# A change to a kernel

A Trainium2 kernel in raw Bass. Each change is traced through the code before it is run; then its result is given, and at the end why.

## The inputs

From the reference program:

~~~python
D_MODEL = 1024
BATCH = 1
SEQ = 1024
DEPTH = 1
DEC_BATCH = 8
DEC_SEQ = 8
PAST_LEN = 1024
PAGE_SIZE = 128
M_HEADS = 4
M_DQK = 128
M_DV = D_MODEL // M_HEADS
M_CHUNK = 64
A_HEADS = 16
A_KV = 4
A_HD = D_MODEL // A_HEADS
A_GROUP = A_HEADS // A_KV
WINDOW = 128
WIN_CACHE = min(WINDOW, PAST_LEN)
D_FF = 4 * D_MODEL
EPS = 1e-6
F_BIAS = 3.0
_SIZES = (M_HEADS * M_DQK, M_HEADS * M_DQK, M_HEADS * M_DV, M_HEADS * M_DV, M_HEADS, M_HEADS,
          A_HEADS * A_HD, A_KV * A_HD, A_KV * A_HD, D_MODEL, D_MODEL)
D_IN = 2 * M_HEADS * M_DQK + 2 * M_HEADS * M_DV + 2 * M_HEADS + A_HEADS * A_HD + 2 * A_KV * A_HD + 2 * D_MODEL
kernel_name = 'hybrid_mlstm_swa_sink_decoder_step'
_drawn_inputs = setup_inputs
def setup_inputs(seed: int = 0) -> dict:
    key = jax.random.key(seed)
    ks = jax.random.split(key, 20)
    nrm = lambda k, shape, scale: jax.random.normal(k, shape, jnp.float32) * scale
    b_i = nrm(ks[9], (DEPTH, M_HEADS), 0.1)
    b_f = F_BIAS + nrm(ks[10], (DEPTH, M_HEADS), 0.5)
    return {
        'x_prompt': nrm(ks[0], (BATCH, SEQ, D_MODEL), 1.0),
        'x_sample': nrm(ks[1], (DEC_BATCH, DEC_SEQ, D_MODEL), 1.0),
        'state_C': nrm(ks[2], (DEPTH, DEC_BATCH, M_HEADS, M_DQK, M_DV), 0.3),
        'state_n': nrm(ks[3], (DEPTH, DEC_BATCH, M_HEADS, M_DQK), 1.0),
        'state_m': jax.random.uniform(ks[4], (DEPTH, DEC_BATCH, M_HEADS), jnp.float32, -1.0, 1.0),
        'cache_k': nrm(ks[5], (DEPTH, DEC_BATCH, WIN_CACHE, A_KV, A_HD), 1.0),
        'cache_v': nrm(ks[6], (DEPTH, DEC_BATCH, WIN_CACHE, A_KV, A_HD), 1.0),
        'norm_attn': 1.0 + nrm(ks[7], (DEPTH, D_MODEL), 0.02),
        'w_in': nrm(ks[8], (DEPTH, D_MODEL, D_IN), D_MODEL ** -0.5),
        'b_gate': jnp.concatenate([b_i, b_f], axis=-1),
        'mlstm_norm': 1.0 + nrm(ks[11], (DEPTH, M_HEADS * M_DV), 0.02),
        'sinks': nrm(ks[12], (DEPTH, A_HEADS), 0.5),
        'w_out': nrm(ks[13], (DEPTH, D_MODEL, D_MODEL), D_MODEL ** -0.5),
        'norm_mlp': 1.0 + nrm(ks[14], (DEPTH, D_MODEL), 0.02),
        'w_up': nrm(ks[15], (DEPTH, D_MODEL, D_FF), D_MODEL ** -0.5),
        'w_down': nrm(ks[16], (DEPTH, D_FF, D_MODEL), D_FF ** -0.5),
        'norm_final': 1.0 + nrm(ks[17], (D_MODEL,), 0.02),
    }
def setup_inputs(seed=0):
    import zlib
    import numpy as np
    out = dict(_drawn_inputs(seed))
    spreads = {}
    factors = {'mlstm_norm': 21.572, 'sinks': 200.0, 'norm_mlp': 9.047, 'norm_final': 23.528}
    for name, (base, spread) in spreads.items():
        noise = np.random.default_rng([zlib.crc32(name.encode()), seed]).standard_normal(out[name].shape)
        drawn = base * np.exp(spread * noise) if base else spread * noise
        out[name] = __import__('jax').numpy.asarray(drawn.astype(out[name].dtype))
    for name, factor in factors.items():
        out[name] = (out[name] * factor).astype(out[name].dtype)
    return out
~~~

## The kernel

This version passes the check below. Parts that the changes do not touch are left out, as marked.

~~~python
from contextlib import ExitStack
import concourse.bass as bass
# ... lines 3 to 8 stand in the diff
D = 1024
SEQ = 1024
NSEQ = 8
DSEQ = 8
T = SEQ + NSEQ * DSEQ
NT = (T + P - 1) // P
KT = D // P
MH = 4
# ... lines 17 to 19 left out
HD = 64
NKV = 4
GRP = 4
# ... lines 23 to 25 left out
BIG = 1e30
C_MQ = 0
C_MK = C_MQ + MH * DK
C_MV = C_MK + MH * DK
C_MO = C_MV + MH * DV
C_GATE = C_MO + MH * DV
C_AQ = C_GATE + 2 * MH
C_AK = C_AQ + D
C_AV = C_AK + NKV * HD
C_GA = C_AV + NKV * HD
C_GB = C_GA + D
WCOLS = 256
BLK = KT * (WCOLS + 8)
CHUNKS = [(0, 384), (384, 384), (768, 320)]
QK_SCALE = float(DK) ** -0.5
ATT_SCALE = float(HD) ** -0.5
NG = FF // WCOLS
def rows_of(i):
    return P if i < NT - 1 else T - P * (NT - 1)
# ... lines 45 to 52 left out
BLOCKS = block_list()
NPROJ = len(BLOCKS) - 4
# ... lines 55 to 57 left out
FIRST_UNIT = [sum(n_units(x) for x in range(b)) for b in range(NPROJ + 1)]
PROJ_UNITS = FIRST_UNIT[NPROJ]
OUT_UNITS = 4 * NT
B_MLP = len(BLOCKS)
RING = 3
# ... lines 63 to 73 left out
def spread(units, slots):
    n, out, at = sum(slots), [], 0
    for k in range(len(slots)):
        upto = -(-len(units) * sum(slots[:k + 1]) // n)
        out.append(units[at:upto])
        at = upto
# ... lines 80 to 86 left out
def ml_fills(units, first):
    parts = spread(units, [first] + [n for x in SLOTS for n in x])
    out, at = [], 1
# ... lines 90 to 99 left out
def samples_before(s):
    p, x = divmod(s, NT)
    return p + (x > SAMPLE_AT)
def pairs_in(x):
    return {SAMPLE_AT: (0, 1)}.get(x, (x - SAMPLE_AT + 1,) if x > SAMPLE_AT else ())
PAIRS = NSEQ
def pairs_before(s):
    p, x = divmod(s, NT)
    return p * PAIRS + sum(len(pairs_in(y)) for y in range(x))
# ... lines 109 to 114 stand in the diff
        for _u in range(n_units(_b)):
            GATES[_b, _u] = len(GATES)
def layer_kernel(nc, x_prompt, x_sample, state_C, state_n, state_m, cache_k, cache_v, norm_attn, w_in, b_gate,
                 mlstm_norm, sinks, w_out, norm_mlp, w_up, w_down, norm_final,
# ... lines 119 to 132 left out
    with ctx:
# ... lines 134 to 138 left out
        def sem(name):
            return ctx.enter_context(nc.semaphore(name))
        bank = [ctx.enter_context(nc.psum_tensor(f"bank{n}", [P, 512], F32)) for n in range(8)]
        ident = sb("ident", [P, P])
# ... lines 143 to 155 left out
        sink_b = sb("sink_b", [P, 16])
# ... lines 157 to 164 left out
        with s:
# ... lines 166 to 182 left out
            with ExitStack() as s2:
                a2 = scope_alloc(s2)
# ... lines 185 to 194 left out
            row_f = a("row_f", [MH, T])
            row_t = a("row_t", [MH, T])
            row_b = a("row_b", [MH, T])
            row_m = a("row_m", [MH, T])
            row_x = a("row_x", [MH, T])
            row_r = a("row_r", [MH, T])
            q4 = a("q4", [P, T])
        vaug = (vaug0, vaug1)
        with ExitStack() as s:
# ... lines 204 to 216 stand in the diff
                a2 = scope_alloc(s2)
                kc = a2("kc", [P, 2, NKV * HD])
                vc = a2("vc", [P, 2, NKV * HD])
                kcT = a2("kcT", [P, 2, 2, P])
                sprob = a2("sprob", [P, 2, 192])
                spT = a2("spT", [P, 2, P])
                o2 = a2("o2", [P, P])
                qsmp = a2("qsmp", [P, 2, NSEQ, GRP, DSEQ])
# ... lines 225 to 241 left out
        consts = sem("consts")
# ... lines 243 to 249 left out
        free_a = sem("free_a")
# ... lines 251 to 290 left out
        cin_out = [sem(f"cin_out{n}") for n in range(2)]
        pc_out = sem("pc_out")
        at_s = sem("at_s")
        at_m = sem("at_m")
# ... lines 295 to 300 stand in the diff
        at_o = sem("at_o")
        kc_in = [sem(f"kc_in{n}") for n in range(2)]
        vc_in = [sem(f"vc_in{n}") for n in range(2)]
        mask_made = sem("mask_made")
# ... lines 305 to 353 left out
        def cols(i):
            return slice(i * P, i * P + rows_of(i))
        def done_before(b):
            if b < NPROJ:
                return gemm_a, FIRST_UNIT[b + 1]
            return gemm_v, NT * (b - NPROJ + 1)
        S_PER = NT
        AQ_BLOCKS = (12, 14)
        GB_BLOCKS = (24, 25)
        def out_ring(m):
# ... lines 364 to 369 stand in the diff
        @block.sync
        def _(sp):
            def load_block(b):
                kind = BLOCKS[b][0]
                if b >= 2:
                    sp.wait_ge(*done_before(b - 2))
                r = raw[:, b % 2, 0:KT * WCOLS].rearrange("p (k c) -> p k c", k=KT)
# ... lines 377 to 381 left out
                elif kind in ("v", "mk", "mq", "av", "ak"):
                    c0 = {"v": C_MV, "mk": C_MK, "mq": C_MQ, "av": C_AV, "ak": C_AK}[kind]
                    c0 += WCOLS * (BLOCKS[b][1] if len(BLOCKS[b]) > 1 else 0)
                    sp.dma_start(r, w_in_k[:, :, c0:c0 + WCOLS]).then_inc(raw_in[b % 2], 16)
                elif kind == "out":
                    cq = BLOCKS[b][1]
                    src = w_out[0].rearrange("(p h g c) n -> h p c g n", p=2, h=2, g=GRP)
                    for h in range(2):
                        for p in range(2):
                            sp.dma_start(r[64 * h:64 * h + 64, GRP * p:GRP * p + GRP, :],
                                         src[h, p, :, :, cq * WCOLS:(cq + 1) * WCOLS]).then_inc(raw_in[b % 2], 16)
                else:
                    c0 = {"aq": C_AQ, "mo": C_MO, "ga": C_GA, "gb": C_GB}[kind]
                    _, p, gg = BLOCKS[b]
                    for h in range(2):
                        for g in range(2):
                            at = c0 + (2 * p + h) * 256 + (2 * gg + g) * HD
                            sp.dma_start(r[:, :, (2 * g + h) * HD:(2 * g + h + 1) * HD],
                                         w_in_k[:, :, at:at + HD]).then_inc(raw_in[b % 2], 16)
            def small(dst, src):
                sp.dma_start(dst, src, allow_slow_non_contiguous=True).then_inc(const_in, 16)
# ... lines 403 to 440 left out
            def load_bc(s):
# ... lines 442 to 445 left out
                for q in range(2):
                    sp.dma_start(bc[:, s % 2, 2 * q:2 * q + 2, 0:rows_of(i)],
                                 gate_rows[q, 2 * p:2 * p + 2, cols(i)].unsqueeze(0)
                                 .broadcast_to([P, 2, rows_of(i)])).then_inc(bc_in[s % 2], 16)
# ... lines 450 to 505 left out
            def sampled(fills):
# ... lines 507 to 530 left out
                sp.dma_start(p_v[0, 0].rearrange("t h d -> t (h d)"), avn[:, NT - 2, :]).then_inc(out_dma, 16)
                for s in range(NSEQ):
                    at = slice(s * DSEQ, (s + 1) * DSEQ)
                    sp.dma_start(s_k[0, s, WIN - DSEQ:].rearrange("t h d -> t (h d)"),
                                 kout[at, 1, :]).then_inc(out_dma, 16)
                    sp.dma_start(s_v[0, s, WIN - DSEQ:].rearrange("t h d -> t (h d)"),
                                 avn[at, NT - 1, :]).then_inc(out_dma, 16)
# ... lines 538 to 556 left out
            def up_dma(g, slot):
                sp.dma_start(raw[:, slot, 0:KT * WCOLS].rearrange("p (k c) -> p k c", k=KT),
                             w_up_k[:, :, bass.ds(g * WCOLS, WCOLS)]).then_inc(raw_in[slot], 16)
# ... lines 560 to 566 left out
            sp.wait_ge(gemm_a, PROJ_UNITS + UP_UNITS)
            dn_dma(0)
            with sp.Fori(2, NG) as g:
                sp.wait_ge(gemm_a, g * UP_UNITS + PROJ_UNITS)
# ... lines 571 to 575 left out
            sp.wait_ge(gemm_a, PROJ_UNITS + UP_UNITS * NG)
# ... lines 577 to 588 left out
        def _(pe):
            def tr(out, in_, rows):
                return nc.tensor.transpose(out, in_, ident[0:rows, 0:rows])
            def norm_transposes(t, src):
# ... lines 593 to 595 left out
                for h in range(2):
# ... lines 597 to 599 left out
                    for k in range(4):
                        last = tr(bank[4 + n % 4][:, k * P:k * P + rows],
                                  src[0:rows, i % 2, (4 * h + k) * P:(4 * h + k + 1) * P], rows)
                    last.then_inc(norm_tp, 1)
# ... lines 604 to 611 stand in the diff
                    (w, x), k = PASSES[step // KT], step % KT
                    if u == 0 and step == 2 * KT:
# ... lines 614 to 626 stand in the diff
                pe.wait_ge(free_a, NT)
                def part(b, at, tiles, c):
                    for x, i in enumerate(tiles):
                        last = tr(bank[b][0:MH, at + x * P:at + x * P + rows_of(i)],
                                  gnat[0:rows_of(i), i, c:c + MH], rows_of(i))
                    return last
                pe.wait_ge(norm_lo, 2 * NT)
                part(4, 0, range(0, 4), 0).then_inc(gate_tp, 1)
                part(5, 0, range(4, 8), 0).then_inc(gate_tp, 1)
                part(6, 0, [8], 0)
                part(6, 64, [8], MH).then_inc(gate_tp, 1)
                part(7, 0, range(0, 4), MH).then_inc(gate_tp, 1)
                pe.wait_ge(gate_ev, 1)
                part(4, 0, range(4, 8), MH).then_inc(gate_tp, 1)
# ... lines 641 to 726 left out
            def mlstm(p):
                pe.wait_ge(free_a, FIRST_UNIT[4 * p + 4])
# ... lines 729 to 735 left out
                for x in range(NT):
# ... lines 737 to 749 left out
                        ml_pair(s, pairs[1])
                        fill(slots[x][2])
                    if x + 1 < NT:
                        ml_scores(s + 1)
# ... lines 754 to 780 stand in the diff
                if pair == NB:
# ... lines 782 to 797 stand in the diff
                pe.wait_ge(kc_in[b % 2], 16 * (b // 2 + 1))
                if b >= 1:
                    pe.wait_ge(sk_e, b)
                for p in range(2):
                    last = tr(bank[3][:, p * P:(p + 1) * P], kc[:, b % 2, p * P:(p + 1) * P], P)
                last.then_inc(sk_t, 1)
            def ss_scores(b):
# ... lines 805 to 807 left out
                    pe.wait_ge(ss_m, b)
                for kv in range(NKV):
                    p, half = divmod(kv, 2)
                    at = slice(64 * half, 64 * half + 64)
# ... lines 812 to 818 stand in the diff
                if b >= 1:
                    pe.wait_ge(ss_te, b)
                tr(bank[5][:, 0:P], sprob[:, b % 2, 0:P], P)
                tr(bank[5][0:64, P:2 * P], sprob[:, b % 2, P:192], P).then_inc(ss_t, 1)
            def ss_values(b):
# ... lines 824 to 828 left out
                nc.tensor.matmul(bank[6][:, 0:256], spT[0:64, 1, :], avn[0:64, NT - 1, :], start=False,
                                 stop=True).then_inc(ss_v, 1)
            def ss_outputs(b):
                pe.wait_ge(ss_o2, b + 1)
                if b >= 1:
# ... lines 834 to 849 stand in the diff
                        fill(fills[n + 1])
                        at_transposes(u)
                    if n % 2:
# ... lines 853 to 862 stand in the diff
                pe.wait_ge(at_o, NB)
                ss_keys(0)
                ss_scores(0)
                pe.wait_ge(ko_e, 2)
# ... lines 867 to 878 left out
            def attention():
                pe.wait_ge(ml_te, 2 * S_PER)
                pe.wait_ge(ml_sc, 2 * PAIRS)
                pe.wait_ge(consts, 4)
# ... lines 883 to 888 left out
            pe.wait_ge(consts, 1)
# ... lines 890 to 923 left out
            def up_unit(g, u, slot, hslot):
                tile, (c0, cn) = u // 3, CHUNKS[u % 3]
                n = hslot * UP_UNITS + u
                pe.wait_ge(free_a, g * UP_UNITS + (PROJ_UNITS + u - 3))
# ... lines 928 to 939 left out
            def down(g, wait_b, slot, hslot):
                pe.wait_ge(w_lo_done, wait_b)
                pe.wait_ge(lo_done, g * UP_UNITS + UP_UNITS)
                for n, i in enumerate(DN_ORDER):
                    if i == NT - 1:
                        passes, at = ((w_hi, hid_hi), (w_lo, hid_hi)), slice(SEQ, SEQ + P)
                    else:
                        passes, at = ((w_hi, hid_hi), (w_hi, hid_lo), (w_lo, hid_hi)), cols(i)
# ... lines 948 to 983 left out
        def _(act):
            chain = [0]
            def link(ins):
                chain[0] += 1
                ins.then_inc(act_chain, 1)
                act.wait_ge(act_chain, chain[0])
            def split(b, half=None):
                act.wait_ge(raw_in[b % 2], RAW_AT[b])
                at = part_cols(b, half)
                nc.scalar.activation(w_hi[:, b % 2, at], raw[:, b % 2, at], ACT.Copy)\
                    .then_inc(w_hi_half if half == 0 else w_hi_done, 1)
            def square(t, src, to):
# ... lines 996 to 998 left out
                ins = nc.scalar.activation(to[0:rows, :], src, ACT.Square,
                                           accum_out=stat[0:rows, t // NT, t % NT:t % NT + 1])
                ins.then_inc(norm_sq, 1)
            def round_x(t):
                i = t % NT
                for h in range(2):
                    n = 2 * t + h
                    act.wait_ge(norm_tp, n + 1)
                    if t >= NT and h == 0:
                        act.wait_ge(gemm_v, 3 * NT + i + 1)
                    nc.scalar.activation(xT_hi[:, 4 * h:4 * h + 4, cols(i)], half_view(4 + n % 4, rows_of(i)),
                                         ACT.Copy).then_inc(norm_hi, 1)
# ... lines 1011 to 1017 stand in the diff
                    off = 8 if b == 0 else 0
                    if b == 0:
                        nc.scalar.activation(gnat[0:r, u, :], src[0:r, 0:8], ACT.Copy)
                    if b == 4 and u == 0:
# ... lines 1022 to 1024 left out
                    nc.scalar.activation(dst, src[0:r, off:off + DV], ACT.Copy).then_inc(free_a, 1)
                elif kind == "av":
# ... lines 1027 to 1030 left out
                    nc.scalar.activation(avn[0:r, u, :], src[0:r, 0:WCOLS], ACT.Copy).then_inc(free_a, 1)
                elif kind == "ak":
                    tile, (c0, cn) = u // 3, CHUNKS[u % 3]
                    if u == 0:
                        act.wait_ge(cin_out[0], 64)
# ... lines 1036 to 1045 stand in the diff
                        j = BLOCKS[b][1] * GRP + 2 * BLOCKS[b][2] + tile
                        dst = aqT[:, j, c0:c0 + cn]
                    else:
                        dst = (mk if kind == "mk" else mq)(BLOCKS[b][1], tile, slice(c0, c0 + cn))
                    nc.scalar.activation(dst, src[:, 0:cn], ACT.Copy,
                                         scale=QK_SCALE if kind == "mq" else 1.0).then_inc(free_a, 1)
                else:
                    c0, cn = CHUNKS[u % 3]
# ... lines 1054 to 1056 left out
                    nc.scalar.activation(sig[:, m % 2, 0:cn], src[:, 0:cn], ACT.Tanh, scale=0.5).then_inc(free_a, 1)
            def gate_rows_act():
                act.wait_ge(const_in, 16 * 9)
                def row(dst, at, n, b, c, bias, wait):
                    act.wait_ge(gate_tp, wait)
                    return nc.scalar.activation(dst[:, at:at + n], bank[b][0:MH, c:c + n], ACT.Identity,
                                                bias=bias[:, :])
# ... lines 1064 to 1072 left out
                nc.scalar.activation(row_t[:, :], row_t[:, :], ACT.Ln, bias=1.0).then_inc(gate_ln, 1)
            def gate_exps():
                act.wait_ge(gate_arg, 1)
                nc.scalar.activation(row_t[:, :], row_t[:, :], ACT.Exp).then_inc(gate_exp, 1)
                nc.scalar.activation(q4[64:64 + MH, :], row_m[:, :], ACT.Exp, scale=-1.0).then_inc(gate_exp, 1)
                nc.scalar.activation(q4[96:96 + MH, :], row_i[:, :], ACT.Exp).then_inc(gate_exp, 1)
            def ml_weights(s):
                n = rows_of(tile_of_step(s))
                act.wait_ge(ml_wa, s + 1)
                nc.scalar.activation(wgt[0:n, s % 2, :, 0:n], wgt[0:n, s % 2, :, 0:n], ACT.Exp).then_inc(ml_we, 1)
            def ml_keys(s):
# ... lines 1084 to 1092 left out
                for hh in range(2):
                    ins = nc.scalar.activation(kw[0:n, s % 2, hh, :], bank[4][0:n, hh * P:(hh + 1) * P], ACT.Copy,
                                               scale=nat[0:n, i, 3, 2 * p + hh:2 * p + hh + 1])
                ins.then_inc(ml_kw, 1)
            def ml_second(s):
# ... lines 1098 to 1105 left out
                nc.scalar.activation(hh_b[0:n, s % 2, :, 0, :], by_group(bank[6][0:n, 0:DV]), ACT.Copy,
                                     scale=small[0:n, s % 2, 2:3]).then_inc(ml_h0, 1)
                for hh in range(2):
# ... lines 1109 to 1111 left out
                    ins = nc.scalar.activation(by_group(hjunk[0:n, :]), hh_b[0:n, s % 2, :, hh, :], ACT.Square,
                                               accum_out=small[0:n, s % 2, 4 + hh:5 + hh])
# ... lines 1114 to 1125 left out
            def mlstm_act(p):
# ... lines 1127 to 1131 left out
                for x in range(NT):
# ... lines 1133 to 1140 left out
                    if x == SAMPLE_AT:
                        fill(slots[x][2])
                    if x + 1 < NT:
                        ml_keys(s + 1)
# ... lines 1145 to 1165 stand in the diff
                nc.scalar.activation(aqT[:, p * GRP:(p + 1) * GRP, cols(i)], half_view(7, P), ACT.Copy).then_inc(at_o, 1)
            def ss_keys(b):
                act.wait_ge(sk_t, b + 1)
                if b >= 2:
                    act.wait_ge(ss_s, b - 1)
                nc.scalar.activation(kcT[:, b % 2, :, :], bank[3][:, 0:256].rearrange("c (p w) -> c p w", p=2),
                                     ACT.Copy).then_inc(sk_e, 1)
            def ss_exps(b):
                act.wait_ge(ss_m, b + 1)
                nc.scalar.activation(sst[:, b % 2, 3:4], sst[:, b % 2, 3:4], ACT.Exp)
                nc.scalar.activation(sprob[:, b % 2, :], sprob[:, b % 2, :], ACT.Exp, bias=sst[:, b % 2, 2:3],
                                     scale=ATT_SCALE, accum_out=sst[:, b % 2, 4:5]).then_inc(ss_e, 1)
            def ss_pT(b):
# ... lines 1179 to 1182 left out
                nc.scalar.activation(spT[0:64, 1, :], bank[5][0:64, P:2 * P], ACT.Copy).then_inc(ss_te, 1)
            def ss_out(b):
                act.wait_ge(ss_ot, b + 1)
                for half in range(2):
                    at = slice(64 * half, 64 * half + 64)
                    src = bank[7][at, 0:P].rearrange("c (p h r) -> c p h r", p=2, h=2)[:, :, half, :]
                    dst = aqT[at, :, SEQ + b * DSEQ:SEQ + (b + 1) * DSEQ]
                    for p in range(2):
                        ins = nc.scalar.activation(dst[:, p * GRP:(p + 1) * GRP, :],
                                                   src[:, p, :].rearrange("c (g t) -> c g t", g=GRP), ACT.Copy)
                ins.then_inc(ss_o, 1)
# ... lines 1194 to 1205 stand in the diff
                        at_prev(u)
                    if n % 2:
                        at_out(u // 2)
            def sampled_act(fills):
                act.wait_ge(ko_t, 2)
                nc.scalar.activation(kout[:, 0, :], bank[5][:, 0:256], ACT.Copy).then_inc(ko_e, 1)
                nc.scalar.activation(kout[0:64, 1, :], bank[6][0:64, 0:256], ACT.Copy).then_inc(ko_e, 1)
# ... lines 1213 to 1255 left out
            act.wait_ge(gemm_a, PROJ_UNITS)
            for i in range(NT):
# ... lines 1258 to 1261 left out
                nc.scalar.activation(xT_hi[:, :, cols(i)], hT[:, :, cols(i)], ACT.Copy).then_inc(mg_hi, 1)
# ... lines 1263 to 1265 left out
            def split_mlp(raw_n, slot):
                act.wait_ge(raw_in[slot], raw_n)
                n = KT * WCOLS
                nc.scalar.activation(w_hi[:, slot, 0:n], raw[:, slot, 0:n], ACT.Copy).then_inc(w_hi_done, 1)
# ... lines 1270 to 1278 left out
            def read_up(g, hslot, raw_n, slot):
                for u in range(UP_UNITS):
                    tile, (c0, cn) = u // 3, CHUNKS[u % 3]
                    n = hslot * UP_UNITS + u
                    act.wait_ge(gemm_a, g * UP_UNITS + (PROJ_UNITS + u + 1))
# ... lines 1284 to 1309 left out
        def _(dve):
            chain = [0]
            def link(ins):
                chain[0] += 1
                ins.then_inc(dve_chain, 1)
                dve.wait_ge(dve_chain, chain[0])
            def split(b, half=None):
# ... lines 1317 to 1320 left out
                at = part_cols(b, half)
                ins = nc.vector.tensor_tensor(w_lo[:, b % 2, at], raw[:, b % 2, at], w_hi[:, b % 2, at].bitcast(F32),
# ... lines 1323 to 1346 left out
            def gate_scans():
# ... lines 1348 to 1352 left out
                for b in range(NSEQ):
                    at = slice(SEQ + b * DSEQ, SEQ + (b + 1) * DSEQ)
# ... lines 1355 to 1379 left out
            def gate_columns():
                dve.wait_ge(gate_q4, 3)
                for b, i0, k, r in ((4, 0, 4, P), (5, 4, 4, P), (6, 8, 1, 64)):
                    for q in range(4):
                        if q != 1:
                            src = bank[b][0:r, 0:k * P].rearrange("t (i q h) -> t i q h", q=4, h=32)[:, :, q, 0:MH]
                            ins = nc.vector.tensor_copy(nat[0:r, i0:i0 + k, q, :], src)
                ins.then_inc(gate_nat, 1)
            def ml_exponents(s):
# ... lines 1389 to 1397 left out
                for hh in range(2):
                    ins = nc.vector.scalar_tensor_tensor(wgt[0:n, s % 2, hh, 0:n], bc[0:n, s % 2, hh, 0:n],
# ... lines 1400 to 1402 left out
            def ml_weigh(s):
# ... lines 1404 to 1407 left out
                nc.vector.tensor_tensor(w, bank[5][0:n, 0:256].rearrange("s (h t) -> s h t", h=2)[:, :, 0:n], w,
                                        ALU.mult).then_inc(ml_sw, 1)
# ... lines 1410 to 1416 left out
            def sampled_states(p, g):
                hh, j = divmod(g, 4)
                dve.wait_ge(ml_su, PAIRS * p + g + 1)
                for half in range(2):
                    b = 4 * half + j
                    v = Cin[:, hh, b, :]
                    ins = nc.vector.scalar_tensor_tensor(v, v, dec[:, 2 * p + hh, 8 + b:9 + b], bank[4 + half][:, 0:VA],
                                                         ALU.mult, ALU.add)
                ins.then_inc(ml_sc, 1)
            def ml_second(s):
# ... lines 1427 to 1434 left out
                nc.vector.tensor_scalar(hh_b[0:n, s % 2, :, 1, :], by_group(bank[7][0:n, 0:DV]), small[0:n, s % 2, 3:4], None,
                                        ALU.mult).then_inc(ml_h1, 1)
                if i < NT - 1:
# ... lines 1438 to 1443 left out
                    for hh in range(2):
                        if i == 0:
                            ins = nc.vector.tensor_copy(Cst[:, p, hh, :], bank[4 + hh][:, 0:VA])
                        else:
                            ins = nc.vector.scalar_tensor_tensor(Cst[:, p, hh, :], Cst[:, p, hh, :],
# ... lines 1449 to 1457 left out
            def mlstm_dve(p):
# ... lines 1459 to 1463 left out
                for x in range(NT):
# ... lines 1465 to 1474 left out
                    if x == SAMPLE_AT:
                        sampled_states(p, pairs[1])
                        fill(slots[x][2])
                    if x + 1 < NT:
# ... lines 1479 to 1521 stand in the diff
                    dve.wait_ge(mask_io, 16 * 17)
                if b >= 2:
                    dve.wait_ge(ss_t, b - 1)
                st = sst[:, b % 2]
                own = WIN + DSEQ * (NSEQ - 1 - b)
                for x, lo, hi, m in ((0, 0, WIN, 0), (5, WIN, WIN + 64, own)):
                    ins = nc.vector.tensor_tensor_reduce(out=sprob[:, b % 2, lo:hi], in0=bank[4][:, lo:hi],
                                                         in1=smask[:, m:m + hi - lo], scale=1.0, scalar=-BIG,
# ... lines 1530 to 1534 left out
                nc.vector.tensor_tensor(st[:, 3:4], sink_s[:, :], st[:, 1:2], ALU.subtract).then_inc(ss_m, 1)
            def ss_divide(b):
                dve.wait_ge(ss_e, b + 1)
                st = sst[:, b % 2]
# ... lines 1539 to 1541 left out
                nc.vector.tensor_scalar(v, v, st[:, 5:6], None, ALU.mult).then_inc(ss_p, 1)
            def ss_gather(b):
# ... lines 1544 to 1546 left out
                if b == 0:
                    link(nc.vector.memset(o2[:, :], 0.0))
                for kv in range(NKV):
                    at = slice(32 * kv, 32 * kv + 32)
                    half = kv % 2
                    ins = nc.vector.tensor_copy(o2[at, 64 * half:64 * half + 64], bank[6][at, kv * HD:(kv + 1) * HD])
                ins.then_inc(ss_o2, 1)
# ... lines 1554 to 1571 stand in the diff
                dve.wait_ge(at_v, NB)
                for p in range(2):
                    ins = nc.vector.tensor_copy(qsmp[:, p, :, :, :].rearrange("c b g t -> c g b t"),
                                                aqT[:, p * GRP:(p + 1) * GRP, SEQ:T]
                                                .rearrange("c g (b t) -> c g b t", t=DSEQ))
# ... lines 1577 to 1586 left out
            def gated(b, u):
                kind, p, gg = BLOCKS[b]
# ... lines 1589 to 1591 left out
                dve.wait_ge(free_a, FIRST_UNIT[b] + u + 1)
                h = hT[:, j, c0:c0 + cn]
                g = sig[:, m % 2, 0:cn]
                if kind == "mo":
                    link(nc.vector.tensor_scalar(g, g, 1.0, mnorm[:, j:j + 1], ALU.add, ALU.mult))
                    nc.vector.tensor_tensor(h, h, g, ALU.mult).then_inc(sg_use, 1)
                elif kind == "ga":
                    dve.wait_ge(sg_use, m - 5)
                    nc.vector.scalar_tensor_tensor(h, g, 1.0, h, ALU.add, ALU.mult).then_inc(sg_use, 1)
                else:
# ... lines 1602 to 1606 left out
                    nc.vector.scalar_tensor_tensor(h, a, 0.5, h, ALU.mult, ALU.add).then_inc(sg_use, 1)
# ... lines 1608 to 1634 left out
            for i in range(NT):
# ... lines 1636 to 1638 left out
                nc.vector.tensor_tensor(xT_lo[:, :, cols(i)], hT[:, :, cols(i)], xT_hi[:, :, cols(i)].bitcast(F32),
                                        ALU.subtract).then_inc(mg_lo, 1)
            def split_mlp(count, slot):
                dve.wait_ge(w_hi_done, count)
                n = KT * WCOLS
                nc.vector.tensor_tensor(w_lo[:, slot, 0:n], raw[:, slot, 0:n], w_hi[:, slot, 0:n].bitcast(F32),
                                        ALU.subtract).then_inc(w_lo_done, 1)
# ... lines 1646 to 1671 left out
            def hidden(g, hslot, count, slot):
                for u in range(UP_UNITS):
# ... lines 1674 to 1680 left out
                    ins = nc.vector.tensor_tensor(hid_lo[:, hslot, tile, c0:c0 + n], sqr[:, u % 2, 0:n],
                                                  hid_hi[:, hslot, tile, c0:c0 + n].bitcast(F32), ALU.subtract)
                    if n < cn:
                        ins = nc.vector.tensor_tensor(hid_hi[:, hslot, tile, T:T + NS], sqr[:, u % 2, n:cn],
# ... lines 1685 to 1731 left out
        def _(pool):
            chain = [0]
            def link(ins):
                chain[0] += 1
                ins.then_inc(pool_chain, 1)
                pool.wait_ge(pool_chain, chain[0])
            def keep_where(t, pattern, base, ch, op, fill):
                return nc.gpsimd.affine_select(out=t, in_=t, compare_op=op, fill=fill, base=base, pattern=pattern,
                                               channel_multiplier=ch)
# ... lines 1741 to 1764 left out
            nc.gpsimd.memset(q4[:, :], 0.0).then_inc(consts, 1)
            link(nc.gpsimd.memset(row_r[:, :], 1.0))
            nc.gpsimd.memset(row_r[:, 0:SEQ:P], 0.0)
            nc.gpsimd.memset(row_r[:, SEQ:T:DSEQ], 0.0).then_inc(consts, 1)
            def ml_query(s):
# ... lines 1770 to 1772 left out
                if i == 0:
                    pool.wait_ge(free_a, FIRST_UNIT[4 * p + 4])
                if s >= 2:
                    pool.wait_ge(ml_n, s - 1)
                if i < NT - 1:
                    nc.gpsimd.tensor_tensor(qs[:, s % 2, :, 0:n], hT[:, p * GRP:p * GRP + 2, cols(i)], bc[:, s % 2, 2:4, 0:n],
                                            ALU.mult).then_inc(ml_qs, 1)
                    return
                for hh in range(2):
                    dst = qz[:, hh, :, :].rearrange("c a (j x) -> c a j x", x=40)[:, :, :, 0:DSEQ]
                    ins = nc.gpsimd.tensor_tensor(dst, mq(p, hh, cols(i)).rearrange("c (a j t) -> c a j t", a=2, t=DSEQ),
# ... lines 1784 to 1786 left out
            def ml_keys(s):
# ... lines 1788 to 1792 left out
                for hh in range(2):
                    ins = nc.gpsimd.tensor_tensor(kwz[:, hh, :, :],
# ... lines 1795 to 1821 left out
            pool.wait_ge(ml_t, 2 * S_PER)
            link(nc.gpsimd.memset(smask[0:DSEQ, :], 0.0))
            keep_where(smask[0:DSEQ, 0:WIN], [[1, WIN]], -1, -1, ALU.is_ge, -BIG)
            new = smask[0:DSEQ, WIN:MASKW]
# ... lines 1826 to 1836 stand in the diff
        "mlstm_norm", "sinks", "w_out", "norm_mlp", "w_up", "w_down", "norm_final"]
_OUTS = [(1, SEQ, D), (NSEQ, DSEQ, D), (1, 1, MH, DK, DV), (1, 1, MH, DK), (1, 1, MH),
         (1, 1, WIN, NKV, HD), (1, 1, WIN, NKV, HD), (1, NSEQ, MH, DK, DV), (1, NSEQ, MH, DK), (1, NSEQ, MH),
         (1, NSEQ, WIN, NKV, HD), (1, NSEQ, WIN, NKV, HD)]
def kernel(**inputs):
# ... lines 1842 to 1847 left out
    for name in _INS:
        a = _np.ascontiguousarray(inputs[name])
        arrays[f"in_{name}"] = a
        args.append(nc.dram_tensor(f"in_{name}", a.shape, _mybir.dt.from_np(a.dtype), kind="ExternalInput").ap())
    for i, shape in enumerate(_OUTS):
        args.append(nc.dram_tensor(f"out_{i}", shape, _mybir.dt.float32, kind="ExternalOutput").ap())
# ... lines 1854 to 1856 left out
~~~

## The check

Each version is built for the chip and then run in the instruction-level simulator with its race detector on. The run must end, and the outputs must be finite and agree with the reference within bounds. A version can fail by a data race, a semaphore race, a deadlock, NaN or inf, wrong values, a read of memory that it has not written, or a refusal by the build. The simulator fills memory that was never written with NaN and refuses most reads of bytes that still belong to an earlier tile.

## Change 1, to the kernel above

~~~diff
--- before.py
+++ after.py
@@ -3,6 +3,7 @@
 from concourse import mybir
 F32 = mybir.dt.float32
 F32R = mybir.dt.float32r
+I32 = mybir.dt.int32
 ALU = mybir.AluOpType
 ACT = mybir.ActivationFunctionType
 P = 128
@@ -109,6 +110,15 @@
 HALF = 2 * NB
 FILL_ATT = spread(units_of(15, 23), W_P0 + W_SS + W_P1)
 FILL_P0, FILL_SS, FILL_P1 = FILL_ATT[:HALF + 1], FILL_ATT[HALF + 1:-HALF - 1], FILL_ATT[-HALF - 1:]
+ATT_FIRST = FIRST_UNIT[15]
+ATT_UNITS = [sum(len(x) for x in y) for y in (FILL_P0, FILL_SS, FILL_P1)]
+BANK_OF, BANK_BEFORE, _used = [], [], {}
+for _n in range(PROJ_UNITS):
+    _at = _n - ATT_FIRST
+    in_prompt = 0 <= _at < ATT_UNITS[0] or ATT_UNITS[0] + ATT_UNITS[1] <= _at < sum(ATT_UNITS)
+    BANK_OF.append(_n % 2 if in_prompt else _n % RING)
+    BANK_BEFORE.append(_used.get(BANK_OF[_n]))
+    _used[BANK_OF[_n]] = _n
 GATES = {}
 for _b in range(NPROJ):
     if BLOCKS[_b][0] in ("mo", "ga", "gb"):
@@ -204,13 +214,14 @@
             a = scope_alloc(s)
             a("under_hT", [P, KT, T])
             avn = a("avn", [P, NT, NKV * HD])
-            akz = a("akz", [P, NKV, T])
+            akT = a("akT", [P, 2, T])
             aqT = a("aqT", [P, KT, T])
-            amask = a("amask", [P, 2 * P])
+            amask = a("amask", [P, P])
+            nbig = a("nbig", [P, 1])
             smask = a("smask", [P, MASKW])
             with ExitStack() as s2:
                 a2 = scope_alloc(s2)
-                prob = a2("prob", [P, 2, GRP, 2 * P])
+                prob = a2("prob", [P, 2, GRP, P])
                 pT = a2("pT", [P, 2, 2, GRP * P])
                 ast = a2("ast", [P, 2, 6, GRP])
             with ExitStack() as s2:
@@ -295,6 +306,7 @@
         at_e = sem("at_e")
         at_p = sem("at_p")
         at_t = sem("at_t")
+        at_pc = sem("at_pc")
         at_p0 = sem("at_p0")
         at_p1 = sem("at_p1")
         at_v = sem("at_v")
@@ -364,6 +376,8 @@
             return 8 if m < 3 * NT else 4
         def at_unit(u):
             return u % (2 * NB) // 2, u // (2 * NB), u % 2
+        def score_bank(u, half):
+            return bank[2 + 2 * (u % 2) + half]
         def prev_count(u):
             return u + 1 - 2 * (at_unit(u)[1] + 1)
         block = ctx.enter_context(nc.Block())
@@ -604,8 +618,8 @@
             PASSES = ((w_hi, xT_hi), (w_hi, xT_lo), (w_lo, xT_hi))
             def proj_unit(b, u):
                 n = FIRST_UNIT[b] + u
-                if n >= RING:
-                    pe.wait_ge(free_a, n - RING + 1)
+                if BANK_BEFORE[n] is not None:
+                    pe.wait_ge(free_a, BANK_BEFORE[n] + 1)
                 if u == 0:
                     pe.wait_ge(w_hi_done, b + 1)
                 for step in range(3 * KT):
@@ -614,13 +628,13 @@
                         pe.wait_ge(w_lo_done, b + 1)
                     if BLOCKS[b][0] in NATURAL:
                         rhs = w_view(w, b, k)
-                        out = bank[n % RING][0:rows_of(u), 0:WCOLS + 8 if b == 0 else WCOLS]
+                        out = bank[BANK_OF[n]][0:rows_of(u), 0:WCOLS + 8 if b == 0 else WCOLS]
                         lhsT = x[:, k, cols(u)]
                     else:
                         tile, (c0, cn) = u // 3, CHUNKS[u % 3]
                         lhsT = w_stat(w, b, k, tile)
                         rhs = x[:, k, c0:c0 + cn]
-                        out = bank[n % RING][:, 0:cn]
+                        out = bank[BANK_OF[n]][:, 0:cn]
                     last = nc.tensor.matmul(out, lhsT, rhs, start=(step == 0), stop=(step == 3 * KT - 1))
                 last.then_inc(gemm_a, 1)
             def gate_transposes():
@@ -754,27 +768,23 @@
                         fill(slots[x][-1])
                 ml_transposes(s0 + NT - 1)
             def at_scores(u):
-                i, p, half = at_unit(u)
-                kv = 2 * p + half
+                i, p, gg = at_unit(u)
                 lo = 0 if i else P
-                if u >= 1:
-                    pe.wait_ge(at_m, u)
-                for g in range(GRP):
-                    out = bank[3 + g // 2][:, (g % 2) * 256 + lo:(g % 2) * 256 + 256]
-                    last = nc.tensor.matmul(out, aqT[:, p * GRP + g, cols(i)],
-                                            akz[:, kv, (i - 1) * P + lo:(i + 1) * P], start=True, stop=True)
+                if u >= 2:
+                    pe.wait_ge(at_e, u - 1)
+                for g in range(2):
+                    for half in range(2):
+                        at = slice(64 * half, 64 * half + 64)
+                        out = score_bank(u, half)[:, g * 256 + lo:g * 256 + 256]
+                        last = nc.tensor.matmul(out, aqT[at, p * GRP + 2 * gg + g, cols(i)],
+                                                akT[at, p, (i - 1) * P + lo:(i + 1) * P], start=True, stop=True)
                 last.then_inc(at_s, 1)
             def at_transposes(u):
-                i, p, half = at_unit(u)
                 pe.wait_ge(at_p, u + 1)
-                if i and prev_count(u) > 1:
-                    pe.wait_ge(at_p0, prev_count(u) - 1)
                 if u >= 1:
-                    pe.wait_ge(at_p1, u)
-                for kb in range(2 if i else 1):
-                    kb = kb if i else 1
-                    for g in range(GRP):
-                        last = tr(bank[5 + kb][:, g * P:(g + 1) * P], prob[:, u % 2, g, kb * P:(kb + 1) * P], P)
+                    pe.wait_ge(at_pc, u)
+                for x in range(GRP):
+                    last = tr(bank[6][:, x * P:(x + 1) * P], prob[:, u % 2, x, :], P)
                 last.then_inc(at_t, 1)
             def at_values(pair):
                 i, p, _ = at_unit(2 * pair)
@@ -782,16 +792,18 @@
                     pe.wait_ge(ss_o, NSEQ)
                 elif pair:
                     pe.wait_ge(at_o, pair)
-                for half in range(2):
-                    u, kv = 2 * pair + half, 2 * p + half
-                    for kb in range(2):
-                        if kb:
-                            pe.wait_ge(at_p1, u + 1)
-                        elif i:
-                            pe.wait_ge(at_p0, prev_count(u))
-                        if kb or i:
-                            last = nc.tensor.matmul(bank[7][64 * half:64 * half + 64, :],
-                                                    avn[:, i - 1 + kb, kv * HD:(kv + 1) * HD], pT[:, half, kb, :],
+                u = 2 * pair + 1
+                for kb in range(2):
+                    if kb:
+                        pe.wait_ge(at_p1, u + 1)
+                    elif i:
+                        pe.wait_ge(at_p0, prev_count(u))
+                    if kb or i:
+                        for half in range(2):
+                            kv = 2 * p + half
+                            out = bank[7][64 * half:64 * half + 64, :].rearrange("d (a c) -> d a c", a=2)
+                            last = nc.tensor.matmul(out, avn[:, i - 1 + kb, kv * HD:(kv + 1) * HD],
+                                                    pT[:, :, kb, 256 * half:256 * half + 256],
                                                     start=(kb == 0 or i == 0), stop=(kb == 1))
                 last.then_inc(at_v, 1)
             def ss_keys(b):
@@ -812,7 +824,7 @@
                     q = qsmp[at, p, b, :, :].rearrange("c g t -> c (g t)")
                     out = bank[4][32 * kv:32 * kv + 32, :]
                     nc.tensor.matmul(out[:, 0:P], q, kcT[at, b % 2, p, :], start=True, stop=True)
-                    last = nc.tensor.matmul(out[:, P:192], q, akz[at, kv, SEQ:T], start=True, stop=True)
+                    last = nc.tensor.matmul(out[:, P:192], q, akT[at, p, SEQ:T], start=True, stop=True)
                 last.then_inc(ss_s, 1)
             def ss_transposes(b):
                 pe.wait_ge(ss_p, b + 1)
@@ -834,16 +846,17 @@
                     pe.wait_ge(ss_o, b)
                 tr(bank[7][:, 0:P], o2[:, :], P).then_inc(ss_ot, 1)
             def prompt(p, fills):
-                pe.wait_ge(free_a, FIRST_UNIT[15 + 2 * p])
+                pe.wait_ge(free_a, ATT_FIRST + (ATT_UNITS[0] + ATT_UNITS[1] if p else 0))
                 if p:
                     pe.wait_ge(ss_te, NSEQ)
                 u0 = p * HALF
                 at_scores(u0)
+                at_scores(u0 + 1)
                 fill(fills[0])
                 for n in range(HALF):
                     u = u0 + n
-                    if n + 1 < HALF:
-                        at_scores(u + 1)
+                    if n + 2 < HALF:
+                        at_scores(u + 2)
                         at_transposes(u)
                         fill(fills[n + 1])
                     else:
@@ -853,10 +866,8 @@
                         at_values(u // 2)
             def sampled(fills):
                 for x, i in enumerate((NT - 2, NT - 1)):
-                    for kv in range(NKV):
-                        p, half = divmod(kv, 2)
-                        last = nc.tensor.matmul(bank[5 + x][0:rows_of(i), p * P:(p + 1) * P], akz[:, kv, cols(i)],
-                                                ident[:, :], start=(half == 0), stop=(half == 1))
+                    for p in range(2):
+                        last = tr(bank[5 + x][0:rows_of(i), p * P:(p + 1) * P], akT[:, p, cols(i)], P)
                     last.then_inc(ko_t, 1)
                 fill(fills[0])
                 pe.wait_ge(free_a, FIRST_UNIT[17])
@@ -1011,7 +1022,7 @@
             def read_unit(b, u):
                 kind = BLOCKS[b][0]
                 n = FIRST_UNIT[b] + u
-                src = bank[n % RING]
+                src = bank[BANK_OF[n]]
                 act.wait_ge(gemm_a, n + 1)
                 if kind == "v":
                     r = rows_of(u)
@@ -1036,10 +1047,7 @@
                         act.wait_ge(cin_out[1], 64)
                         act.wait_ge(pc_out, 64)
                         act.wait_ge(ml_t, 2 * S_PER)
-                    for half in range(2):
-                        at = slice(64 * half, 64 * half + 64)
-                        ins = nc.scalar.activation(akz[at, 2 * tile + half, c0:c0 + cn], src[at, 0:cn], ACT.Copy)
-                    ins.then_inc(free_a, 1)
+                    nc.scalar.activation(akT[:, tile, c0:c0 + cn], src[:, 0:cn], ACT.Copy).then_inc(free_a, 1)
                 elif kind in ("mk", "mq", "aq"):
                     tile, (c0, cn) = u // 3, CHUNKS[u % 3]
                     if kind == "aq":
@@ -1145,21 +1153,21 @@
                         fill(slots[x][-1])
                 ml_third(s0 + NT - 1)
             def at_exps(u):
-                i = at_unit(u)[0]
-                lo = 0 if i else P
                 act.wait_ge(at_m, u + 1)
+                if u >= 2:
+                    act.wait_ge(at_t, u - 1)
                 nc.scalar.activation(ast[:, u % 2, 3, :], ast[:, u % 2, 3, :], ACT.Exp)
-                for g in range(GRP):
-                    v = prob[:, u % 2, g, lo:]
-                    ins = nc.scalar.activation(v, v, ACT.Exp, bias=ast[:, u % 2, 2, g:g + 1], scale=ATT_SCALE,
-                                               accum_out=ast[:, u % 2, 4, g:g + 1])
+                for x in range(GRP):
+                    g = x % 2
+                    ins = nc.scalar.activation(prob[:, u % 2, x, :], score_bank(u, x // 2)[:, g * 256 + P:g * 256 + 256],
+                                               ACT.Exp, bias=ast[:, u % 2, 2, x:x + 1], scale=ATT_SCALE,
+                                               accum_out=ast[:, u % 2, 4, x:x + 1])
                 ins.then_inc(at_e, 1)
             def at_prev(u):
-                if at_unit(u)[0] == 0:
-                    return
                 act.wait_ge(at_t, u + 1)
-                act.wait_ge(at_v, u // 2)
-                nc.scalar.activation(pT[:, u % 2, 0, :], bank[5][:, :], ACT.Copy).then_inc(at_p0, 1)
+                if u >= 2:
+                    act.wait_ge(at_v, u // 2)
+                nc.scalar.activation(pT[:, u % 2, 0, :], bank[6][:, :], ACT.Copy).then_inc(at_pc, 1)
             def at_out(pair):
                 i, p, _ = at_unit(2 * pair)
                 act.wait_ge(at_v, pair + 1)
@@ -1194,12 +1202,13 @@
             def prompt_act(p, fills):
                 u0 = p * HALF
                 at_exps(u0)
+                at_exps(u0 + 1)
                 fill(fills[0])
                 for n in range(HALF):
                     u = u0 + n
-                    if n + 1 < HALF:
+                    if n + 2 < HALF:
                         at_prev(u)
-                        at_exps(u + 1)
+                        at_exps(u + 2)
                         fill(fills[n + 1])
                     else:
                         fill(fills[n + 1])
@@ -1479,43 +1488,39 @@
                         ml_weigh(s + 1)
                         fill(slots[x][-1])
             def at_mask(u):
-                i, p, half = at_unit(u)
-                kv = 2 * p + half
-                lo = 0 if i else P
+                i, p, gg = at_unit(u)
                 dve.wait_ge(at_s, u + 1)
                 if u == 0:
                     dve.wait_ge(consts, 5)
                 if u == HALF:
                     dve.wait_ge(ss_v, NSEQ)
                     dve.wait_ge(ss_ot, NSEQ)
-                if u >= 2:
-                    dve.wait_ge(at_t, u - 1)
                 st = ast[:, u % 2]
-                for g in range(GRP):
-                    src = bank[3 + g // 2][:, (g % 2) * 256 + lo:(g % 2) * 256 + 256]
-                    ins = nc.vector.tensor_tensor_reduce(out=prob[:, u % 2, g, lo:], in0=src, in1=amask[:, lo:],
-                                                         scale=1.0, scalar=-BIG, op0=ALU.add, op1=ALU.max,
-                                                         accum_out=st[:, 0, g:g + 1])
+                later = amask[:, :].bitcast(I32).unsqueeze(1).broadcast_to([P, 2, P])
+                def part(half, kb):
+                    return score_bank(u, half)[:, :].rearrange("q (g b k) -> q g b k", g=2, b=2)[:, :, kb, :]
+                for half in range(2):
+                    prev = part(half, 0) if i else nbig[:, :].unsqueeze(2).broadcast_to([P, 2, P])
+                    ins = nc.vector.copy_predicated(part(half, 1), later, prev)
                 link(ins)
-                sk = sink_b[:, kv * GRP:(kv + 1) * GRP]
-                link(nc.vector.scalar_tensor_tensor(st[:, 1, :], st[:, 0, :], ATT_SCALE, sk, ALU.mult, ALU.max))
+                for half in range(2):
+                    ins = nc.vector.tensor_reduce(st[:, 0, 2 * half:2 * half + 2], part(half, 1), mybir.AxisListType.X,
+                                                  ALU.max)
+                link(ins)
+                sk = sink_b[:, :].rearrange("t (v g) -> t v g", g=GRP)[:, 2 * p:2 * p + 2, 2 * gg:2 * gg + 2]
+                def by_half(x):
+                    return st[:, x, :].rearrange("t (v g) -> t v g", g=2)
+                link(nc.vector.scalar_tensor_tensor(by_half(1), by_half(0), ATT_SCALE, sk, ALU.mult, ALU.max))
                 nc.vector.tensor_scalar(st[:, 2, :], st[:, 1, :], -1.0, None, ALU.mult)
-                nc.vector.tensor_tensor(st[:, 3, :], sk, st[:, 1, :], ALU.subtract).then_inc(at_m, 1)
+                nc.vector.tensor_tensor(by_half(3), sk, by_half(1), ALU.subtract).then_inc(at_m, 1)
             def at_divide(u):
-                lo = 0 if at_unit(u)[0] else P
                 dve.wait_ge(at_e, u + 1)
                 st = ast[:, u % 2]
                 link(nc.vector.tensor_tensor(st[:, 5, :], st[:, 4, :], st[:, 3, :], ALU.add))
                 link(nc.vector.reciprocal(st[:, 5, :], st[:, 5, :]))
-                for g in range(GRP):
-                    v = prob[:, u % 2, g, lo:]
-                    ins = nc.vector.tensor_scalar(v, v, st[:, 5, g:g + 1], None, ALU.mult)
-                ins.then_inc(at_p, 1)
-            def at_own(u):
-                dve.wait_ge(at_t, u + 1)
-                if u >= 2:
-                    dve.wait_ge(at_v, u // 2)
-                nc.vector.tensor_copy(pT[:, u % 2, 1, :], bank[6][:, :]).then_inc(at_p1, 1)
+                v = prob[:, u % 2, :, :]
+                nc.vector.tensor_tensor(v, v, st[:, 5, :].unsqueeze(2).broadcast_to([P, GRP, P]),
+                                        ALU.mult).then_inc(at_p, 1)
             def ss_mask(b):
                 dve.wait_ge(ss_s, b + 1)
                 if b == 0:
@@ -1554,18 +1559,19 @@
             def prompt_dve(p, fills):
                 u0 = p * HALF
                 at_mask(u0)
+                at_mask(u0 + 1)
                 at_divide(u0)
                 fill(fills[0])
                 for n in range(HALF):
                     u = u0 + n
-                    if n + 1 < HALF:
-                        at_mask(u + 1)
-                        at_own(u)
+                    if n + 2 < HALF:
+                        at_mask(u + 2)
                         at_divide(u + 1)
                         fill(fills[n + 1])
                     else:
+                        if n + 1 < HALF:
+                            at_divide(u + 1)
                         fill(fills[n + 1])
-                        at_own(u)
             def sampled_dve(fills):
                 fill(fills[0])
                 dve.wait_ge(free_a, FIRST_UNIT[17])
@@ -1826,11 +1832,18 @@
             own = DSEQ * (NSEQ - 1)
             link(keep_where(new, [[-1, MASKW - WIN]], own, 1, ALU.is_ge, -BIG))
             keep_where(new, [[1, MASKW - WIN]], -own, 0, ALU.is_ge, -BIG).then_inc(mask_made, 1)
-            for kv in range(NKV):
-                link(nc.gpsimd.memset(akz[64 * (1 - kv % 2):64 * (1 - kv % 2) + 64, kv, :], 0.0))
-            link(nc.gpsimd.memset(amask[:, :], 0.0))
-            keep_where(amask[:, 0:P], [[1, P]], -1, -1, ALU.is_ge, -BIG).then_inc(consts, 1)
-            keep_where(amask[:, P:2 * P], [[-1, P]], 0, 1, ALU.is_ge, -BIG).then_inc(consts, 1)
+            nc.gpsimd.memset(nbig[:, :], -BIG).then_inc(consts, 1)
+            link(nc.gpsimd.memset(amask[:, :], 1.0))
+            keep_where(amask[:, :], [[1, P]], -1, -1, ALU.is_ge, 0.0).then_inc(consts, 1)
+            for u in range(2 * HALF):
+                pool.wait_ge(at_pc, u + 1)
+                raw_p, own_p = pT[:, u % 2, 0, :], pT[:, u % 2, 1, :]
+                nc.gpsimd.affine_select(out=own_p, in_=raw_p, compare_op=ALU.is_ge, fill=0.0, base=0,
+                                        pattern=[[0, GRP], [1, P]], channel_multiplier=-1).then_inc(at_p1, 1)
+                if at_unit(u)[0]:
+                    pool.wait_ge(at_p1, u + 1)
+                    nc.gpsimd.affine_select(out=raw_p, in_=raw_p, compare_op=ALU.is_ge, fill=0.0, base=-1,
+                                            pattern=[[0, GRP], [-1, P]], channel_multiplier=1).then_inc(at_p0, 1)
             for t in range(NT, 3 * NT):
                 rms(t)
 _INS = ["x_prompt", "x_sample", "state_C", "state_n", "state_m", "cache_k", "cache_v", "norm_attn", "w_in", "b_gate",
~~~

### Trace

1. The diff, hunk by hunk.
 - `I32` is added.
 - `ATT_FIRST`, `ATT_UNITS`, `BANK_OF`, `BANK_BEFORE`: projection units in the prompt phases use banks 0 and 1, the others `n % RING`.
 - `akz [P,4,T]` becomes `akT [P,2,T]`, `amask` halves, `nbig` is new and `prob` halves; later buffers move down.
 - New semaphore `at_pc`, new `score_bank` (banks 2 to 5).
 - `proj_unit`, `read_unit`: new bank and wait.
 - PE: two-deep scores, transposes in bank 6, values with kb outermost, `akT` in the sampled part.
 - ACT: exponentials read PSUM and write `prob`; `at_prev` copies bank 6.
 - DVE: `copy_predicated` in PSUM, `tensor_reduce`, one multiply; `at_own` goes.
 - Pool: `affine_select` splits `pT`, raising `at_p1` and `at_p0`.

2. Algebra. Pool keeps 1.0 in `amask` where k-1-q >= 0, so `later` is k > q. There the own score is replaced by the previous block's score at the same k, at distance q+128-k < 128. The rest has k <= q. Exactly 128 window keys share 128 columns. For i = 0 the replacement is -1e30, whose exponential is 0. After the transpose Pool keeps q-k >= 0 as own and k-q-1 >= 0 as previous, the same partition of keys.

3. Head order. Exponential x reads `score_bank(u, x // 2)` at g = x % 2, so x = 2*half+g. `st[:, 0, 2 * half:2 * half + 2]` and the `sk` slice `[2p:2p+2, 2gg:2gg+2]` agree. Values read `pT[:, :, kb, 256 * half:256 * half + 256]`, shape [128,2,256], N = 512, one bank. Output column is gg*256+g*128, which is head 2*gg+g, as `at_out` stores it. Values match the old meaning.

4. Does the kb-outer order break accumulation? The two halves write partitions 0-63 and 64-127 of bank 7. By the Trainium skill's PSUM page, `first_mm` clears bits per bank and 32-partition quadrant, so half 1's start leaves half 0 alone. For i = 0 the start is on kb = 1. The score matmuls use row tiles 0 and 64, but each half has its own bank, and the same page only bars different row tiles from one bank at the same time.

5. Score banks. u = 0: banks 2, 3; u = 1: 4, 5; u = 2 waits `at_e` 1, raised after the exponentials of 0, themselves after `at_m` 1. Middle u = 9 waits `at_e` 8, so unit 7 is done. u = 31 waits 30. Mask(u+1) and exponentials(u) use different pairs. Bank 6: transposes(u) wait `at_pc` u. No collision inside the loop.

6. Does a projection unit meet bank 2? `prompt(p)` waits for `free_a` over every unit issued before it: `ATT_FIRST`, then plus the first two counts. Units inside use n % 2. Sampled units may return to bank 2, but transposes(15) waited `at_p` 16, after `at_e` 16; unit 31 likewise. `BANK_BEFORE` names the true last tenant, always an earlier unit, and ACT frees in order.

7. Sampled boundaries. The key transposes use banks 5 and 6: bank 5's readers ended before `at_p` 16; bank 6's reader raises `at_pc` 16, Pool then raises `at_p1` 16, which values(7) awaits. Returning, `ss_te` 8 covers banks 3, 4 and 5, `ss_outputs` awaited `ss_o2` 8 for bank 6, and values(8) awaits `ss_o` for bank 7. The transposed `akT` gives column p*128+64*half+d, the `kout` order.

8. `pT` lifetime. ACT at u = 2 waits `at_v` 1, so values(0) has read slots 0 and 1. Pool waits `at_pc` u+1, behind that. Pool writes own, waits `at_p1` u+1, then overwrites raw in place. `at_p0` rises for u = 2..15 (14) and 18..31 (28); `prev_count(3)` = 2, `prev_count(15)` = 14, `prev_count(19)` = 16: exact.

9. `prob` and `ast`. Exponentials(u) wait `at_t` u-1, so transposes(u-2) are done. DVE issues mask(2) after divide(0), and divide(0) waited `at_e` 1, so rows 2 to 4 of the slot are finished with. Could the reduce read stale predicated data? `link(ins)` waits on the second copy. The first lies ahead in a strict FIFO, so the same wait covers it. The reduce, max, add and reciprocal are linked too.

10. Deadlock by hand.
 - PE: scores 0, 1, fill 0, scores 2 (`at_e` 1), transposes 0 (`at_p` 1).
 - DVE: masks 0, 1, divide 0, fill 0, mask 2, divide 1.
 - ACT: exponentials 0, 1, fill 0, prev 0, exponentials 2.
 Each producer precedes its consumer. At n = 1 values(0) needs `at_p1` 2, from prev(1), which needs transposes(1), issued before. At n = 14 DVE divides 15 before its fill; `at_e` 16 came at ACT's n = 13. At n = 15 PE fills, transposes 15 with `at_pc` 15, and prev(15) needs `at_v` 7, from n = 13. No cycle.

11. Constants. `nbig` and `amask` raise `consts` in place of the two old mask increments, so 4 and 5 remain reachable, and DVE's 5 needs both. `akT` is fully written by ACT on 128 partitions, so the removed zeroing leaves no unwritten half. PSUM columns 0-127 at i = 0 are not read.

12. Operand legality. `copy_predicated` has the mask in SBUF and at most one PSUM data input; its fp32 PSUM write is 4-byte. At i = 0 both SBUF inputs start at partition 0. Pool touches only SBUF. `affine_select` gives pattern [4],[128] over a flat 512-element row: the count agrees, but whether the builder wants equal dims is not stated by the Trainium skill.

13. Overlays. If sizes pack in order, `prob` is bytes 0-4096 of its scope, `pT` 4096-12288. `kc` is 0-2048, `vc` 2048-4096. Formerly both lay in slot 0 of `prob`; now `vc` covers slot 1. The wait before those loads is left out, so this stays open. `kcT`, `sprob`, `spT`, `o2` and `qsmp` fall over `pT`: `qsmp` waits `at_v` NB, the others follow `at_o` NB. Backward, DVE at u = 16 waits `ss_v` 8 and `ss_ot` 8 before `at_m` 17, which holds ACT.

14. `smask` also moves down about 9 KiB, into bytes formerly `aqT`. Pool writes it after `ml_t`, while ACT's `ak` reader awaits `cin_out` and `pc_out` too. What earlier buffer lies there, and any preceding Pool wait, is left out. Correction to step 11: counts close, but placement of the constants has the same open end.

15. Weighing. No printed line yields a fault. The riskiest new access is Pool's in-place overwrite of `pT`, closed by `pool.wait_ge(at_p1, u + 1)` and `pe.wait_ge(at_p0, prev_count(u))`. Residual risks are a race from shifted overlays, then a builder refusal of a new operand form. The forecast is a pass.

Verdict before the run: it passes the check (chance of passing: 70 in 100).

### Result

The version passed the check.

## Why change 1 passed

A near version failed with a data race:

~~~text
PsumBankConflict: PSUM bank conflict (core 0): DVE READ(bank6) and the earlier Activation READ(bank6) both use PSUM bank 6, partitions 0-31, and nothing orders them: the earlier instruction is Activation instruction #372 and engine DVE is only synchronized with Activation instructions through #370.
Prior Instruction I-9189 : ACT Activation wait:S[at_v]>=1 out=[dt.float32@pT_set:[[2048, 128], [1, 512]]] in=[dt.float32@bank6_set:[[512, 128], [1, 512]], 0, 1, 0] func=ActivationFunctionType.Copy  update:S[at_pc]++1
[cut]
~~~

From that version to this one (the hunks that bear on the fault; 3 others are left out):

~~~diff
--- before.py
+++ after.py
@@ -785,7 +783,5 @@
                 pe.wait_ge(at_p, u + 1)
                 if u >= 1:
-                    pe.wait_ge(at_p1, u)
-                if prevs_before(u):
-                    pe.wait_ge(at_pc, prevs_before(u))
+                    pe.wait_ge(at_pc, u)
                 for x in range(GRP):
                     last = tr(bank[6][:, x * P:(x + 1) * P], prob[:, u % 2, x, :], P)
@@ -1169,8 +1165,7 @@
                 ins.then_inc(at_e, 1)
             def at_prev(u):
-                if at_unit(u)[0] == 0:
-                    return
                 act.wait_ge(at_t, u + 1)
-                act.wait_ge(at_v, u // 2)
+                if u >= 2:
+                    act.wait_ge(at_v, u // 2)
                 nc.scalar.activation(pT[:, u % 2, 0, :], bank[6][:, :], ACT.Copy).then_inc(at_pc, 1)
             def at_out(pair):
@@ -1527,12 +1522,4 @@
                 nc.vector.tensor_tensor(v, v, st[:, 5, :].unsqueeze(2).broadcast_to([P, GRP, P]),
                                         ALU.mult).then_inc(at_p, 1)
-            def at_own(u):
-                dve.wait_ge(at_t, u + 1)
-                if u >= 2:
-                    dve.wait_ge(at_v, u // 2)
-                nc.vector.tensor_tensor(pT[:, u % 2, 1, :].rearrange("k (x q) -> k x q", x=GRP),
-                                        bank[6][:, :].rearrange("k (x q) -> k x q", x=GRP),
-                                        amask[:, P:2 * P].unsqueeze(1).broadcast_to([P, GRP, P]),
-                                        ALU.mult).then_inc(at_p1, 1)
             def ss_mask(b):
                 dve.wait_ge(ss_s, b + 1)
@@ -1580,5 +1567,4 @@
                     if n + 2 < HALF:
                         at_mask(u + 2)
-                        at_own(u)
                         at_divide(u + 1)
                         fill(fills[n + 1])
@@ -1587,5 +1573,4 @@
                             at_divide(u + 1)
                         fill(fills[n + 1])
-                        at_own(u)
             def sampled_dve(fills):
                 fill(fills[0])
@@ -1848,15 +1833,16 @@
             link(keep_where(new, [[-1, MASKW - WIN]], own, 1, ALU.is_ge, -BIG))
             keep_where(new, [[1, MASKW - WIN]], -own, 0, ALU.is_ge, -BIG).then_inc(mask_made, 1)
-            nc.gpsimd.memset(nbig[:, :], -BIG)
+            nc.gpsimd.memset(nbig[:, :], -BIG).then_inc(consts, 1)
             link(nc.gpsimd.memset(amask[:, :], 1.0))
-            keep_where(amask[:, 0:P], [[1, P]], -1, -1, ALU.is_ge, 0.0).then_inc(consts, 1)
-            keep_where(amask[:, P:2 * P], [[1, P]], 0, -1, ALU.is_ge, 0.0).then_inc(consts, 1)
+            keep_where(amask[:, :], [[1, P]], -1, -1, ALU.is_ge, 0.0).then_inc(consts, 1)
             for u in range(2 * HALF):
-                if at_unit(u)[0] == 0:
-                    continue
-                pool.wait_ge(at_pc, prev_count(u))
-                v = pT[:, u % 2, 0, :]
-                nc.gpsimd.affine_select(out=v, in_=v, compare_op=ALU.is_ge, fill=0.0, base=-1,
-                                        pattern=[[0, GRP], [-1, P]], channel_multiplier=1).then_inc(at_p0, 1)
+                pool.wait_ge(at_pc, u + 1)
+                raw_p, own_p = pT[:, u % 2, 0, :], pT[:, u % 2, 1, :]
+                nc.gpsimd.affine_select(out=own_p, in_=raw_p, compare_op=ALU.is_ge, fill=0.0, base=0,
+                                        pattern=[[0, GRP], [1, P]], channel_multiplier=-1).then_inc(at_p1, 1)
+                if at_unit(u)[0]:
+                    pool.wait_ge(at_p1, u + 1)
+                    nc.gpsimd.affine_select(out=raw_p, in_=raw_p, compare_op=ALU.is_ge, fill=0.0, base=-1,
+                                            pattern=[[0, GRP], [-1, P]], channel_multiplier=1).then_inc(at_p0, 1)
             for t in range(NT, 3 * NT):
                 rms(t)
~~~

The easiest place to break is bank 6. Unit u's transposes fill it, and both the own and the previous block of `pT` must come out of it. In this version one engine reads it in the prompt loop: ACT, in `nc.scalar.activation(pT[:, u % 2, 0, :], bank[6][:, :], ACT.Copy).then_inc(at_pc, 1)`. Pool then makes both masked halves from that SBUF copy. PE refills the bank only after `pe.wait_ge(at_pc, u)`.

The near version kept `at_own`, a DVE read of `bank[6]` released by `dve.wait_ge(at_t, u + 1)`. ACT's `at_prev` was released by the same semaphore, and nothing ordered the two. The message names exactly this pair: DVE READ and Activation READ of bank 6. The printed `at_v` wait of 1 is `u // 2` for u = 2 or 3, the first units with a previous block.

The rule is the message's, and the Trainium skill's PSUM page agrees: different engines may not use one bank and quadrant together, reads included. In the kernel before the change, ACT copied bank 5 and DVE bank 6, so the two reads never shared a bank.

The Pool pair on `pT` is ordered by `pool.wait_ge(at_p1, u + 1)`, and PE's reads by `at_p1` and `at_p0`. A run without those waits: not run.

On a chip. No chip run of this version is shown, and a pass in the simulator leaves that open.

The trace in hindsight. The forecast was right. Step 5 closes bank 6 with `at_pc` and step 1 records that `at_own` goes, but no step says that ACT is then the bank's only reader in the loop, the point the near run turns on. Step 15 ranks the Pool overwrite first instead.

Step 9 holds: `at_e` 1 covers ACT's use of rows 2, 3 and 4. Row 5 is written and read only by DVE's divide, which DVE issues before `at_mask(2)`, and `at_mask(2)` does not write row 5.

The counts in step 8 (14, 28, 2, 14, 16) and the bytes in step 13 recount correctly. Steps 13 and 14 rested on left-out waits and step 12 on an unstated builder rule; the pass settles these for the build and simulator only.

To carry over. When a change merges two PSUM banks into one, list every engine that reads the merged bank: two engines that read the same quadrant of it, released by the same semaphore and with nothing ordering the two, conflict even though neither writes. Copying once to SBUF and splitting there removes the second reader.
